# A change to a kernel

A Trainium2 kernel in raw Bass. Each change is traced through the code before it is run; then its result is given, and at the end why.

## The inputs

From the reference program:

~~~python
D_MODEL = 1024
BATCH = 1
SEQ = 2048
DEPTH = 1
DEC_BATCH = 8
DEC_SEQ = 8
PAST_LEN = 4096
PAGE_SIZE = 128
N_MIXERS = 4
W_GRP = D_MODEL // N_MIXERS
D_IN = 9 * W_GRP
LRU_HEADS = 4
LRU_HD = W_GRP // LRU_HEADS
LRU_CONV = 4
LRU_C = 8.0
SCONV_W = 3
S5_CH = 16
S5_GROUPS = W_GRP // S5_CH
S5_STATE = 64
ATT_HEADS = 4
HEAD_DIM = W_GRP // ATT_HEADS
PATTERNS = ((128, 1), (512, 4), (2048, 16))
MAX_WINDOW = 2048
Q_BLK = 128
REL_BUCKETS = 32
REL_MAX_DIST = 2048
N_GROUPS = 4
EXP_PER_GROUP = 8
N_EXPERTS = N_GROUPS * EXP_PER_GROUP
TOP_K = 2
D_EXPERT = 512
MOE_BLK = 128
EPS = 1e-6
NEG = -1e30
kernel_name = 'hybrid_parallel_groups_decode_step'
~~~

The reference program's inputs, by name, type and shape:

~~~text
x_prompt: float32 [1, 2048, 1024]
x_sample: float32 [8, 8, 1024]
c_prompt: float32 [1, 1024]
c_sample: float32 [8, 1024]
state_lru_h: float32 [1, 8, 256]
state_lru_conv: float32 [1, 8, 3, 256]
state_sconv: float32 [1, 8, 2, 256]
state_s5_re: float32 [1, 8, 16, 64]
state_s5_im: float32 [1, 8, 16, 64]
cache_win_k: float32 [1, 8, 2048, 4, 64]
cache_win_v: float32 [1, 8, 2048, 4, 64]
rel_bias: float32 [32, 4]
mod_w: float32 [1, 1024, 6144]
mod_b: float32 [1, 6144]
norm_mix: float32 [1, 1024]
norm_ffn: float32 [1, 1024]
w_in: float32 [1, 1024, 2304]
lru_conv_w: float32 [1, 4, 256]
lru_conv_b: float32 [1, 256]
lru_wa: float32 [1, 4, 64, 64]
lru_ba: float32 [1, 256]
lru_wx: float32 [1, 4, 64, 64]
lru_bx: float32 [1, 256]
lru_lambda: float32 [1, 256]
sconv_w: float32 [1, 3, 256]
s5_log_dt: float32 [1, 16]
s5_a_re: float32 [1, 16, 64]
s5_a_im: float32 [1, 16, 64]
s5_b_re: float32 [1, 16, 64, 16]
s5_b_im: float32 [1, 16, 64, 16]
s5_c_re: float32 [1, 16, 16, 64]
s5_c_im: float32 [1, 16, 16, 64]
s5_d: float32 [1, 256]
s5_glu_w: float32 [1, 256, 512]
s5_glu_b: float32 [1, 512]
q_norm: float32 [1, 64]
k_norm: float32 [1, 64]
out_norm: float32 [1, 1024]
w_out: float32 [1, 1024, 1024]
router_g_w: float32 [1, 1024, 4]
router_g_b: float32 [1, 4]
router_e_w: float32 [1, 1024, 32]
router_e_b: float32 [1, 32]
moe_w_gate: float32 [1, 32, 1024, 512]
moe_w_up: float32 [1, 32, 1024, 512]
moe_w_down: float32 [1, 32, 512, 1024]
~~~

## The kernel

This version passes the check below. Parts that the changes do not touch are left out, as marked.

~~~python
from contextlib import ExitStack
import numpy as np
import concourse.bass as bass
from concourse import mybir
F32 = mybir.dt.float32
I32 = mybir.dt.int32
ALU = mybir.AluOpType
ACT = mybir.ActivationFunctionType
AX = mybir.AxisListType
P = 128
D = 1024
KT = D // P
TP = 2048
NB, NS = 8, 8
T = TP + NB * NS
W = 256
NT = -(-T // P)
# ... lines 18 to 23 left out
GH = 8
# ... lines 25 to 37 left out
L2 = 640
L3 = 2064
GRP, EPG, NE = 4, 8, 32
MOEB = 256
NBLK = (2 * T + NE * (MOEB - 1)) // MOEB
# ... lines 43 to 48 stand in the diff
DE = 512
FIRST = ["c_silu", "glu_done", "glu_gelu", "glu_y", "h_ready", "hs_ready", "ld_modw0", "ld_modw1",
         "ld_modw2", "ld_modw3", "ld_qkvw", "ld_s5", "ld_vec", "ld_gatew", "ld_wz0", "ld_wz1", "ld_wz2",
         "ld_x0", "ld_x1", "ld_x2", "ld_x3", "ld_x4", "lru_par", "lru_y", "lru_w", "lru_h", "lru_g", "mixer_done", "modT_mm",
         "modT_ready", "mod_mm", "mod_row", "mx_free0", "mx_free1", "mx_free2", "mx_free3", "mx_free4", "mx_full", "norm1_mm",
# ... lines 54 to 56 left out
SECOND = ["att_exp", "att_max", "att_o", "att_pT", "att_ptA", "att_ptV", "att_pv", "att_s", "comb_done", "dest_ready", "gu_mm",
          "h2T_mm", "h2T_ready", "h2_ready", "h2_stored", "hT_mm", "hT_ready", "h_ready2", "lg_free", "lg_mm", "mrg_d",
          "mrg_e", "mrg_o", "mrg_sqrt", "mrg_ss", "odT_mm", "odT_ready", "prj_free", "prj_mm", "qb_ready",
          "route_const", "route_done", "rt_e", "rt_mm", "rt_oh", "rt_x", "silu", "smp_exp", "smp_max", "smp_o", "smp_pT",
          "smp_pt", "smp_pv", "smp_s", "tok_copied", "w_loads", "x1_ready", "x1_sqrt", "x1_ss", "x1_var", "xT_mm", "xtA", "xtV",
          "yA", "yV", "y_mm", "tab_mm", "tab_done",
# ... lines 63 to 71 left out
def build(nc, A, O):
    with ExitStack() as ctx:
        sems = {}
        def S(name):
            name = AGAIN.get(name, name)
            if name not in sems:
                sems[name] = ctx.enter_context(nc.semaphore(name))
            return sems[name]
        def linker(eng, name):
            count = [0]
            def link(ins):
                count[0] += 1
                ins.then_inc(S(name), 1)
                eng.wait_ge(S(name), count[0])
# ... lines 86 to 88 left out
        def take(n, at=None):
            if at is None:
                at = top[0]
                top[0] += n
            assert at + n <= 53200, (at, n)
            return arena[:, at:at + n]
        bank = [ctx.enter_context(nc.psum_tensor(f"bank{i}", [P, 512], F32)) for i in range(8)]
# ... lines 96 to 183 left out
        wg = take(2 * 4096).rearrange("p (s k n) -> p s k n", s=2, k=KT)
        wu = take(2 * 4096).rearrange("p (s k n) -> p s k n", s=2, k=KT)
        wd = take(2 * 4096).rearrange("p (s k n) -> p s k n", s=2, k=4)
        xg = take(2 * 1024).rearrange("p (s d) -> p s d", s=2)
# ... lines 188 to 197 stand in the diff
        bexp = take(NBLK).bitcast(I32)
        used = take(NSUB).bitcast(I32)
        zero_i = take(NPAIR).bitcast(I32)
        rt = [take(NT * 32).rearrange("p (i e) -> p i e", i=NT) for _ in range(6)]
        rs = take(NT * 8 * 3).rearrange("p (n i e) -> p n i e", n=3, i=NT)
# ... lines 203 to 208 left out
        io_i = rs.rearrange("p n i e -> p (n i e)")[:, 0:32].bitcast(I32)
        sub_i = rs.rearrange("p n i e -> p (n i e)")[:, 32:32 + NSUB].bitcast(I32)
# ... lines 211 to 237 left out
        tok_d = dram("tok_d", (NSLOT, 1), I32)
# ... lines 239 to 245 left out
        SCHEDULE += [("row", i) for i in range(NT + 3)]
# ... lines 247 to 287 left out
        def flag(eng, b):
            return eng.value_load(used[0:1, bass.ds(b, 1)], min_val=0, max_val=1)
        def if_used(eng, u, work, signals):
            if u is None:
                work()
                return
            with eng.If(u > 0):
                work()
            with eng.Else():
                for name, before, n in signals:
                    if not (isinstance(before, int) and before == 0):
                        eng.wait_ge(S(name), before)
                    eng.sem_inc(S(name), n)
        def groups(eng, body, signals):
            body(0)
            with eng.Fori(1, LAST) as it:
                if_used(eng, flag(eng, it * 8), lambda: body(it), signals(it))
            if_used(eng, flag(eng, LAST * 8), lambda: body(LAST), signals(LAST))
# ... lines 306 to 316 left out
        def _(sp):
# ... lines 318 to 356 left out
            def bar(step, n):
                if n == 1:
                    for q in range(2):
                        sp.wait_ge(S(f"st_k{q}"), 16 * (9 - q))
                    sp.wait_ge(S("st_qkT"), 16 * NT)
                    sp.wait_ge(S("st_zero_ye"), 16 * 12)
                barrier(sp)(step, n)
            def tab(step):
# ... lines 365 to 381 left out
                for h in range(4):
                    sp.dma_start(t1[:, h, :], bass.AP(tensor=sk1_d.tensor, offset=h * P * L1 + 127, ap=[[L1 - 1, P], [1, 256]])).then_inc(S("ld_t1"), 16)
                    sp.dma_start(t2[:, h, :], bass.AP(tensor=sk2_d.tensor, offset=h * P * L2 + 127, ap=[[L2 - 1, P], [1, 512]])).then_inc(S("ld_t1"), 16)
# ... lines 385 to 447 left out
            def moe(step):
                sp.wait_ge(S("route_done"), 1)
                parts = (("wg", "gu_mm", wg), ("wu", "gu_mm", wu), ("wd", "y_mm", wd))
                def block_(it, s, u):
                    b = it * 8 + 4 * s
                    e = sp.value_load(bexp[0:1, bass.ds(it * 2 + s, 1)], min_val=0, max_val=NE - 1)
                    def work():
                        for name, used_by, w in parts:
                            if not isinstance(it, int) or it > 0:
                                sp.wait_ge(S(used_by), b - 4)
                            sp.dma_start(w[:, s].rearrange("p k n -> p (k n)"),
                                         A[name][bass.ds(e, 1)].rearrange("o p n -> (o p) n")).then_inc(S(f"ld_{name}{s}"), 16)
                    if_used(sp, u, work, [(f"ld_{name}{s}", it * 16, 16) for name, used_by, w in parts])
                def body(it):
# ... lines 462 to 464 left out
            def comb(step):
# ... lines 466 to 478 left out
                for q in range(4):
                    sp.wait_ge(S(f"st_out{q}"), 16 * len(range(q, NT, 4)))
# ... lines 481 to 487 left out
        def _(pool):
# ... lines 489 to 500 left out
            def lru(step, j):
# ... lines 502 to 508 left out
                hh, cc = buf[7 + j], buf[0]
                rows = slice(j * P, j * P + P)
                pool.dma_start(O["p_lru_h"][rows], buf[1][:, TP - 1:TP], allow_slow_non_contiguous=True).then_inc(S("st_mix"), 16)
# ... lines 512 to 555 left out
            def out(step):
                row = {"outA": 0, "outB": 2, "outC": 4}[step[0]]
                pool.wait_ge(S("out_normed"), OUTN[step[0]])
                for j in range(2):
                    pool.dma_start(mix_d[row + j], buf[3 + j][:, 0:T]).then_inc(S("st_mixd"), 16)
# ... lines 561 to 565 left out
            def route(step):
                link(pool.memset(zero_i, 0))
                link(pool.iota(tids, pattern=[[P, NT]], base=0, channel_multiplier=1))
                link(pool.iota(io_i, pattern=[[1, 32]], base=-64, channel_multiplier=0))
                link(pool.iota(sub_i, pattern=[[HB, NSUB]], base=0, channel_multiplier=0))
                link(pool.memset(tri, 1.0))
                link(pool.affine_select(out=tri, in_=tri, compare_op=ALU.is_gt, fill=0.0, base=0, pattern=[[1, P]], channel_multiplier=-1))
                pool.dma_start(tok_d.rearrange("(p b) o -> p (b o)", p=P), zero_i).then_inc(S("st_zero"), 16)
                pool.sem_inc(S("route_const"), 1)
                pool.wait_ge(S("st_zero"), 16)
                pool.wait_ge(S("dest_ready"), 1)
# ... lines 577 to 586 stand in the diff
            def moe(step):
                def pair(it, q):
                    b, s = it * 4 + q, q % 2
                    if not (isinstance(b, int) and b < 2):
                        pool.wait_ge(S("xT_mm"), 2 * b - 2)
                        pool.sem_inc(S("xg_turn"), 1)
                        pool.wait_ge(S(f"ld_xg{s}"), it * 32 + 16 * (q // 2))
                    pool.tensor_copy(tokc[:, s:s + 1], toks[:, bass.ds(b, 1)]).then_inc(S("tok_copied"), 1)
                    pool.wait_ge(S("tok_copied"), b + 1)
                    pool.sem_inc(S("xg_turn"), 1)
                    pool.indirect_dma_start(out=xg[:, s], out_offset=None, in_=h2_d,
                                            in_offset=bass.IndirectOffsetOnAxis(ap=tokc[:, s:s + 1], axis=0)).then_inc(S(f"ld_xg{s}"), 16)
# ... lines 599 to 601 left out
                def body(it):
                    for q in range(4):
                        pair(it, q)
                groups(pool, body, lambda it: [("tok_copied", it * 4, 4)])
            def comb(step):
                for q in range(NT):
# ... lines 608 to 610 left out
                    for k in range(2):
                        pool.indirect_dma_start(out=cy[0:r, q % 4, k], out_offset=None, in_=ye_d,
                                                in_offset=bass.IndirectOffsetOnAxis(ap=dest[0:r, q, k:k + 1], axis=0)).then_inc(S(f"ld_cy{q % 4}"), 16)
# ... lines 614 to 616 left out
        def _(act):
            link = linker(act, "act_own")
            def mod(step):
                act.wait_ge(S("ld_vec"), 16 * 5)
                link(act.activation(cS, cT, ACT.Silu))
# ... lines 622 to 628 left out
            def s5par(step):
# ... lines 630 to 634 left out
                link(act.activation(s5p[:, 13], s5p[:, 4], ACT.Exp, scale=float(CL)))
# ... lines 636 to 708 left out
            def out(step):
                act.wait_ge(S("mixer_done"), ORD[step])
                for j in range(2):
                    link(act.activation(buf[j][:, 0:T], buf[7 + j][:, 0:T], ACT.Square))
                act.sem_inc(S("out_sq"), 1)
                act.wait_ge(S("out_var"), OUTN[step[0]])
                link(act.activation(buf[2][:, 0:T], buf[2][:, 0:T], ACT.Sqrt))
                act.sem_inc(S("out_sqrt"), 1)
# ... lines 717 to 731 left out
                    act.sem_inc(S("qk_sqrt"), 1)
# ... lines 733 to 740 left out
                    act.sem_inc(S("qkT_ready"), 1)
            def bar(step, n):
# ... lines 743 to 745 left out
                if n == 4:
                    for q in range(2):
                        act.wait_ge(S(f"st_ye{q}"), 32 * NSUB // 2)
# ... lines 749 to 789 left out
            def mrg(i):
                r = rows(i)
                if i < NT - 1:
# ... lines 793 to 824 left out
            def route(step):
                act.wait_ge(S("rt_x"), 1)
                link(act.activation(rs[:, 0, :, 0:4], rs[:, 0, :, 0:4], ACT.Exp))
                link(act.activation(rs[:, 1, :, 0], rs[:, 1, :, 0], ACT.Exp))
                act.sem_inc(S("rt_e"), 1)
            def moe(step):
                act.wait_ge(S("route_done"), 1)
                def xt_half(p, s, u):
                    def work():
# ... lines 834 to 873 stand in the diff
                 "row": parts((nrm, 2), (mrg, 0), (logits, 3), (turned, 2)), "route": route, "moe": moe})
        @block.vector
        def _(dve):
            link = linker(dve, "dve_own")
            TT, STT, TS = dve.tensor_tensor, dve.scalar_tensor_tensor, dve.tensor_scalar
            def bc(ap, w):
                return ap.unsqueeze(2).broadcast_to([ap.shape[0], ap.shape[1], w])
            def s5par(step):
                ar, ai, ldt, stp, ex, ang, mag, co, si, abr, abi, zr, zi, m8, t1, t2 = (s5p[:, n] for n in range(16))
                BX, BY, CX, CY = (s5b[:, n] for n in range(4))
# ... lines 884 to 888 left out
                def reduce_angle(dst, shift):
                    link(TS(dst, ang, shift, None, ALU.add))
                    link(TS(mag, dst, float(0.5 / np.pi), 12582912.0, ALU.mult, ALU.add))
                    link(TS(mag, mag, 12582912.0, None, ALU.subtract))
                    link(STT(dst, mag, -6.28125, dst, ALU.mult, ALU.add))
                    link(STT(dst, mag, float(-(2 * np.pi - 6.28125)), dst, ALU.mult, ALU.add))
                    link(TS(dst, dst, 3.1415925, -3.1415925, ALU.min, ALU.max))
                reduce_angle(t1, 0.0)
                reduce_angle(t2, float(np.pi / 2))
                lam = V("lam")
                link(TS(sm[:, 0:2], lam, -1.0, None, ALU.mult))
# ... lines 900 to 903 left out
                link(TS(sm[:, 6:8], y, 2.0, None, ALU.add))
# ... lines 905 to 907 left out
                link(TS(sm[:, 12:14], sm[:, 10:12], 0.0, 1.0 / 17, ALU.mult, ALU.add))
                for q in (15, 13, 11, 9, 7, 5, 3, 1):
                    link(TT(sm[:, 12:14], sm[:, 12:14], sm[:, 10:12], ALU.mult))
                    link(TS(sm[:, 12:14], sm[:, 12:14], 1.0 / q, None, ALU.add))
                link(TT(sm[:, 12:14], sm[:, 12:14], sm[:, 6:8], ALU.mult))
                link(TS(sm[:, 12:14], sm[:, 12:14], 2.0, None, ALU.mult))
                link(STT(sm[:, 12:14], sm[:, 0:2], 0.0, sm[:, 12:14], ALU.max, ALU.add))
                link(TS(sm[:, 8:10], sm[:, 12:14], -4.0, None, ALU.mult))
# ... lines 916 to 922 left out
                link(STT(zr, abr, 1.0, ar, ALU.subtract, ALU.mult))
# ... lines 924 to 1037 left out
            def s5prep(step, j):
                X, Y, CX, CY = (s5b[:, n, GH * j:GH * j + GH] for n in range(4))
                gs = slice(GH * j, GH * j + GH)
# ... lines 1041 to 1068 left out
            def s5(step, j):
                gs = slice(GH * j, GH * j + GH)
# ... lines 1071 to 1136 left out
            def out(step):
                row = {"outA": 0, "outB": 2, "outC": 4}[step[0]]
                for c, (t0, w) in enumerate(CHUNKS):
                    n = base[step] + c
                    dve.wait_ge(S("mx_full"), n + 1)
                    link(TS(buf[2][:, t0:t0 + w], mx(n)[:, 0:w], 1.0 / W, EPS, ALU.mult, ALU.add))
                    dve.sem_inc(S(f"mx_free{n % RB}"), 1)
                dve.sem_inc(S("out_var"), 1)
                dve.wait_ge(S("out_sqrt"), OUTN[step[0]])
                link(dve.reciprocal(buf[2][:, 0:T], buf[2][:, 0:T]))
                for j in range(2):
                    link(STT(buf[3 + j][:, 0:T], buf[7 + j][:, 0:T], V("out_norm", row + j), buf[2][:, 0:T], ALU.mult, ALU.mult))
                dve.sem_inc(S("out_normed"), 1)
                dve.wait_ge(S("st_mixd"), 32 * OUTN[step[0]])
                dve.sem_inc(S("mixer_done"), 1)
# ... lines 1152 to 1172 left out
            def att(step):
# ... lines 1174 to 1196 left out
                def outs(u):
                    if u % 4 == 3:
                        bk = u // 4
                        dve.wait_ge(S("att_pv"), u + 1)
                        link(dve.tensor_copy(ost[:, bk % 2, :, 0:64], bank[4 + bk % 2][:, 0:256].rearrange("p (h c) -> p h c", h=4)))
                        dve.sem_inc(S("att_o"), 1)
# ... lines 1203 to 1309 left out
            def route(step):
                g, e = lg[:, :, 0:4], lg[:, :, 4:36]
                link(dve.memset(hh[HB:P], 0.0))
                link(dve.memset(lg[64:128, NT - 1], 0.0))
# ... lines 1314 to 1316 left out
                it4 = io32[:, 0:4].unsqueeze(1).broadcast_to([P, NT, 4])
                it32 = io32.unsqueeze(1).broadcast_to([P, NT, 32])
                m1, m2, gx = rs[:, 2, :, 0], rs[:, 2, :, 1], rs[:, 0, :, 0:4]
                oh1, oh2, em, t, R, tot = rt
                one4 = rs[:, 2, :, 4:8]
                def first_max(dst, src, mx_, iota, tmp, w):
                    link(dve.tensor_reduce(mx_, src, AX.X, ALU.max))
                    link(TT(tmp, src, bc(mx_, w), ALU.is_equal))
                    link(TT(tmp, tmp, iota, ALU.mult))
                    link(dve.tensor_reduce(rs[:, 2, :, 2], tmp, AX.X, ALU.min))
                    link(TT(dst, iota, bc(rs[:, 2, :, 2], w), ALU.is_equal))
                first_max(one4, g, m1, it4, gx, 4)
                link(TT(gx, g, bc(m1, 4), ALU.subtract))
                link(TS(rs[:, 1, :, 4:8], one4, 1e30, -1e30, ALU.mult, ALU.add))
                for q in range(4):
                    link(TT(em[:, :, 8 * q:8 * q + 8], e[:, :, 8 * q:8 * q + 8], bc(rs[:, 1, :, 4 + q], 8), ALU.add))
                first_max(oh1, em, m1, it32, t, 32)
                link(STT(em, oh1, -2e30, em, ALU.mult, ALU.add))
                first_max(oh2, em, m2, it32, t, 32)
                link(TT(rs[:, 1, :, 0], m2, m1, ALU.subtract))
                dve.sem_inc(S("rt_x"), 1)
                link(dve.memset(oh1[64:128, NT - 1], 0.0))
                link(dve.memset(oh2[64:128, NT - 1], 0.0))
# ... lines 1340 to 1350 left out
                for i in range(NT):
                    link(TT(R[:, i], R[:, i], cnt, ALU.add))
                    link(TT(cnt, cnt, tot[:, i], ALU.add))
                link(TS(pad, cnt, 1.0 / MOEB, (MOEB - 1.0) / MOEB - (MOEB - 1.0) / (2 * MOEB), ALU.mult, ALU.add))
                link(TS(pad, pad, 12582912.0, None, ALU.add))
                link(TS(pad, pad, 12582912.0, float(MOEB), ALU.subtract, ALU.mult))
                link(dve.tensor_tensor_scan(ends, on, pad, 0.0, ALU.mult, ALU.add))
                link(TT(bs, ends, pad, ALU.subtract))
# ... lines 1359 to 1367 stand in the diff
                first = bc(sub4[:, :, 0], 32)
                link(TT(cmpc[0:1], over(ends), first, ALU.is_le))
                link(dve.tensor_reduce(zsum[0:1], cmpc[0:1], AX.X, ALU.add))
                link(TS(zsum[0:1], zsum[0:1], float(NE - 1), None, ALU.min))
                link(dve.tensor_copy(bexp[0:1], zsum[0:1]))
                link(TT(cnt, cnt, bs, ALU.add))
                link(TT(cmpb[0:1], over(bs), first, ALU.is_le))
                link(TT(cmpb[0:1], cmpb[0:1], cmpc[0:1], ALU.subtract))
                link(TT(cmpb[0:1], cmpb[0:1], over(cnt), ALU.mult))
                link(dve.tensor_reduce(zsum[0:1], cmpb[0:1], AX.X, ALU.add))
# ... lines 1378 to 1381 left out
                gp, ex, p1 = rs[:, 2, :, 0], rs[:, 1, :, 0], rs[:, 1, :, 1]
                link(dve.tensor_reduce(gp, gx, AX.X, ALU.add))
                link(dve.reciprocal(gp, gp))
                link(TS(p1, ex, 1.0, None, ALU.add))
                link(dve.reciprocal(p1, p1))
                link(TT(gate[:, :, 0], p1, gp, ALU.mult))
                link(TT(gate[:, :, 1], gate[:, :, 0], ex, ALU.mult))
            def moe(step):
                def xt_half(p, s, u):
                    def work():
# ... lines 1392 to 1434 stand in the diff
                    r = rows(q)
                    g = g2r[0:r, int(q == NT - 1)]
                    dve.wait_ge(S(f"ld_cy{q % 4}"), 32 * (q // 4 + 1))
                    dve.wait_ge(S(f"ld_cx{q % 4}"), 16 * (q // 4 + 1))
                    y1, y2 = cy[0:r, q % 4, 0], cy[0:r, q % 4, 1]
                    link(TS(y1, y1, gate[0:r, q, 0:1], None, ALU.mult))
                    link(STT(y1, y2, gate[0:r, q, 1:2], y1, ALU.mult, ALU.add))
# ... lines 1442 to 1448 left out
        def _(pe):
            mm = pe.matmul
            def mod(step):
                pe.wait_ge(S("ones_ready"), 1)
                pe.wait_ge(S("c_silu"), 1)
                for n in range(12):
# ... lines 1455 to 1458 left out
                    for k in range(KT):
                        mm(o, cS[:, k, :], modw[:, n % 4, k, :], start=(k == 0), stop=False)
                    mm(o, ones[0:1, 0:9], modb[0:1, n * 512:(n + 1) * 512], start=False, stop=True).then_inc(S("mod_mm"), 1)
# ... lines 1462 to 1465 left out
            def norm1(step):
                for c, (t0, w) in enumerate(CHUNKS):
                    if c:
                        pe.wait_ge(S("norm1_var"), c)
                    for k in range(KT):
                        n = c * KT + k
                        pe.wait_ge(S("norm1_sq"), n + 1)
                        mm(bank[0][:, 0:w], ones, sq1[:, n % 2, 0:w], start=(k == 0), stop=(k == KT - 1)).then_inc(S("norm1_mm"), 1)
            def z(step, i):
# ... lines 1475 to 1479 left out
                for c, (t0, w) in enumerate(CHUNKS):
# ... lines 1481 to 1483 left out
                    for k in range(KT):
                        ins = mm(bank[n % 2][:, 0:w], wz[:, i % 3, k, :], hT[:, k, t0:t0 + w], start=(k == 0), stop=(k == KT - 1))
                    ins.then_inc(S("z_mm"), 1)
            def lru(step, j):
                pe.wait_ge(S("lru_y"), j + 1)
                pe.wait_ge(S("ld_gatew"), 16)
                for q in range(2):
                    for c, (t0, w) in enumerate(CHUNKS):
                        n = base[step] + 5 * q + c
                        mx_take(pe, n)
                        mm(mx(n)[:, 0:w], gatew[:, 2 * q + j, :], buf[1][:, t0:t0 + w], start=True, stop=True).then_inc(S("mx_full"), 1)
# ... lines 1495 to 1512 left out
            def s5(step, j):
# ... lines 1514 to 1519 left out
                for g in range(GH):
                    for q, e in enumerate((emat, emat2)):
                        n = b0 + 2 * g + q
                        mx_take(pe, n)
                        mm(mx(n)[:, 0:NC], e[:, g, :], ub[:, g, :], start=True, stop=True).then_inc(S("mx_full"), 1)
                pe.wait_ge(S("s5_g"), j + 1)
                for q in range(4):
                    n = b0 + 16 + q
                    mx_take(pe, n)
                    mm(mx(n), jmat, gg[:, 2 * q:2 * q + 2, :], start=True, stop=True).then_inc(S("mx_full"), 1)
                n = b0 + 20
                mx_take(pe, n)
                mm(mx(n)[:, 0:64], jmat, hb[:, :, NCP:NC], start=True, stop=True).then_inc(S("mx_full"), 1)
                pe.wait_ge(S("s5_h"), j + 1)
                pe.wait_ge(S("toep_ready"), 16 * CL * (j + 1))
                for g in range(GH):
# ... lines 1536 to 1538 left out
                    mm(mx(n)[:, 0:NC], ff[:, g, 1:CL + 1, :], hb[:, g, :], start=False, stop=True).then_inc(S("mx_full"), 1)
# ... lines 1540 to 1550 left out
            def out(step):
                pe.wait_ge(S("out_sq"), OUTN[step[0]])
                for c, (t0, w) in enumerate(CHUNKS):
                    n = base[step] + c
                    mx_take(pe, n)
                    for j in range(2):
                        ins = mm(mx(n)[:, 0:w], ones, buf[j][:, t0:t0 + w], start=(j == 0), stop=(j == 1))
                    ins.then_inc(S("mx_full"), 1)
# ... lines 1559 to 1581 left out
            def tab(step):
                pe.wait_ge(S("ld_tab"), 32)
                for c in range(7):
                    w = min(512, L1 + L2 + L3 - 512 * c)
                    mm(bank[c][0:4, 0:w], rbx[0:33], tabc[0:33, 512 * c:512 * c + w], start=True, stop=True).then_inc(S("tab_mm"), 1)
            def att(step):
# ... lines 1588 to 1590 left out
                def scores(u):
# ... lines 1592 to 1596 left out
                    mm(bank[u % 2][:, 0:128 * len(vt)], qkT[rr, h // 2, q], qkT[rr, 2 + h // 2, k], start=True, stop=True).then_inc(S("att_s"), 1)
                def turn(u):
                    vt = BLOCKS[u // 4][4]
                    pe.wait_ge(S("att_exp"), u + 1)
                    if u >= 2:
                        pe.wait_ge(S("att_ptA" if u % 2 else "att_ptV"), u // 2)
                    for c in range(len(vt)):
                        ins = pe.transpose(bank[2 + u % 2][:, c * P:(c + 1) * P], pp[:, u % 4, c * P:(c + 1) * P], ident)
                    ins.then_inc(S("att_pT"), 1)
# ... lines 1606 to 1623 left out
            def smp(step):
# ... lines 1625 to 1627 left out
                for hf in range(2):
                    for b4 in range(4):
# ... lines 1630 to 1634 left out
                        for c, (c0, w) in enumerate(((0, 512), (512, 512), (1024, 256))):
                            for hp in range(2):
                                mm(bank[c][rr, 0:w], qb[:, b, hp, :], kc[:, b % 2, hp, c0:c0 + w], start=(hp == 0), stop=(hp == 1),
                                   tile_position=(0, 32 * b4))
# ... lines 1639 to 1654 left out
                    for b4 in range(4):
# ... lines 1656 to 1660 left out
                        mm(bank[6][rr, 0:256], spt[0:8, 10, rr], vn[0:8, b], start=False, stop=True,
                           tile_position=(0, 32 * b4)).then_inc(S("smp_pv"), 1)
# ... lines 1663 to 1670 left out
            def prj(i):
# ... lines 1672 to 1675 left out
                for q in range(2):
                    if i:
                        pe.wait_ge(S("prj_free"), 2 * i - 1 + q)
                    for k in range(KT):
                        l = mixl[:, i % 3, k, 0:r] if k < 6 else odt[:, i % 2, k - 6, 0:r]
                        ins = mm(bank[q][0:r], l, wo[:, k, 512 * q:512 * q + 512], start=(k == 0), stop=(k == KT - 1))
# ... lines 1682 to 1692 left out
            def logits(i):
# ... lines 1694 to 1697 left out
                for k in range(KT):
                    mm(bank[5][0:r, 0:36], h2T[:, i % 2, k, 0:r], rw[:, k, :], start=(k == 0), stop=False)
                mm(bank[5][0:r, 0:36], ones[0:1, 0:r], rb[0:1, :], start=False, stop=True).then_inc(S("lg_mm"), 1)
            def route(step):
# ... lines 1702 to 1704 left out
                mm(bank[0][:, :], tri, mf[:, 0:512], start=True, stop=True)
                mm(bank[1][:, 0:32], tri, mf[:, 512:544], start=True, stop=True)
                mm(bank[2][:, :], ones, mf[:, 0:512], start=True, stop=True)
                mm(bank[3][:, 0:32], ones, mf[:, 512:544], start=True, stop=True).then_inc(S("rt_mm"), 1)
            def moe(step):
                pe.wait_ge(S("route_done"), 1)
                def turn(it, m, u):
                    s = m % 2
                    x = xg[:, s].rearrange("p (q k) -> p k q", k=KT)
                    def work():
                        pe.wait_ge(S(f"ld_xg{s}"), it * 32 + 16 * (m // 2) + 16)
                        for h in range(2):
                            for k in range(4):
# ... lines 1718 to 1777 stand in the diff
def _bucket(n):
    n = np.asarray(n).astype(np.int32)
    nf = np.maximum(n, 1).astype(np.float32)
    large = 16 + (np.log(nf / 16) / np.log(2048 / 16) * 16).astype(np.int32)
    return np.where(n < 16, n, np.minimum(large, BK - 1)).astype(np.int32)
def _table_constants():
# ... lines 1784 to 1790 left out
    for d, n in ((d1, near(d1) * 1), (d2, mid(d2) * 1 + far(d2)), (d3, near(d3) * 1 + mid(d3) + far(d3))):
        oh = (np.arange(BK)[:, None] == _bucket(np.clip(d, 0, None))[None]) * (n > 0)
        add = np.where(n > 0, np.log(np.maximum(n, 1)), NEG)
        out.append(np.concatenate([oh, add[None]], axis=0))
    return np.concatenate(out, axis=1).astype(np.float32)
# ... lines 1796 to 1802 left out
def layout(i):
    f = {}
    x = np.concatenate([i["x_prompt"][0], i["x_sample"].reshape(NB * NS, D)], axis=0)
    f["xT"] = x.T.reshape(KT, P, T).transpose(1, 0, 2)
    c = np.concatenate([i["c_prompt"], i["c_sample"]], axis=0)
# ... lines 1808 to 1813 left out
    two = lambda v: np.asarray(v)[0].reshape(-1, 2, P).transpose(2, 1, 0).reshape(P, -1)
    half = lambda v: np.asarray(v)[0].reshape(2, P).T
    vec = [_columns(i["norm_mix"][0]), two(i["lru_conv_w"]), half(i["lru_conv_b"]), half(i["lru_ba"]), half(i["lru_bx"]),
           half(i["lru_lambda"]), two(i["sconv_w"]), half(i["s5_d"]), _columns(i["s5_glu_b"][0]), _columns(i["out_norm"][0]),
# ... lines 1818 to 1821 left out
    f["vec"] = np.concatenate(vec, axis=1)
# ... lines 1823 to 1880 left out
~~~

## The check

Each version is built for the chip and then run in the instruction-level simulator with its race detector on. The run must end, and the outputs must be finite and agree with the reference within bounds. A version can fail by a data race, a semaphore race, a deadlock, NaN or inf, wrong values, a read of memory that it has not written, or a refusal by the build. The simulator fills memory that was never written with NaN and refuses most reads of bytes that still belong to an earlier tile.

## Change 1, to the kernel above

~~~diff
--- before.py
+++ after.py
@@ -43,6 +43,7 @@
 NPAIR = 2 * NBLK
 NSUB = 4 * NBLK
 HB = 64
+HALF = (slice(0, HB), slice(HB, P))
 NSLOT = NBLK * MOEB
 LAST = NBLK // 2 - 1
 assert NBLK % 2 == 0
@@ -188,10 +189,12 @@
         xgT = take(2 * 1024).rearrange("p (s k t) -> p s k t", s=2, k=KT)
         gs = take(512)
         hh = take(512)
-        hhT = take(512).rearrange("p (s k t) -> p s k t", s=2, k=4)
+        hhT = take(1024).rearrange("p (s k t) -> p s k t", s=2, k=4)
         yb = take(2 * 512).rearrange("p (s d) -> p s d", s=2)
         dest = take(NT * 2).bitcast(I32).rearrange("p (i k) -> p i k", k=2)
         gate = take(NT * 2).rearrange("p (i k) -> p i k", k=2)
+        tdst = take(NT * 2).bitcast(I32).rearrange("p (i k) -> p i k", k=2)
+        slot = take(3 * NT * 2).rearrange("p (n i k) -> p n i k", n=3, k=2)
         tids = take(NT).bitcast(I32)
         toks = take(NPAIR).bitcast(I32)
         tokc = take(2).bitcast(I32)
@@ -577,10 +580,10 @@
                 for i in range(NT):
                     r = rows(i)
                     for k in range(2):
-                        pool.indirect_dma_start(out=tok_d, out_offset=bass.IndirectOffsetOnAxis(ap=dest[0:r, i, k:k + 1], axis=0),
+                        pool.indirect_dma_start(out=tok_d, out_offset=bass.IndirectOffsetOnAxis(ap=tdst[0:r, i, k:k + 1], axis=0),
                                                 in_=tids[0:r, i:i + 1], in_offset=None).then_inc(S("st_tok"), 16)
                 pool.wait_ge(S("st_tok"), 16 * 2 * NT)
-                pool.dma_start(toks, tok_d.rearrange("(b p) o -> p (b o)", p=P), allow_slow_non_contiguous=True).then_inc(S("ld_toks"), 16)
+                pool.dma_start(toks, tok_d.rearrange("(p b) o -> p (b o)", p=P)).then_inc(S("ld_toks"), 16)
                 pool.wait_ge(S("ld_toks"), 16)
                 pool.wait_ge(S("h2_stored"), 1)
                 pool.wait_ge(S("route_done"), 1)
@@ -834,40 +837,51 @@
                         act.wait_ge(S("xT_mm"), p * 2 + 2)
                         act.copy(xgT[:, s, 4:8], bank[1][:, :].rearrange("p (k t) -> p k t", k=4)).then_inc(S("xtA"), 1)
                     if_used(act, u, work, [("xtA", p, 1)])
-                def silu(b, n, u):
+                def silu(n, s, u):
+                    b = n * 2 + s
                     def work():
                         act.wait_ge(S("gu_mm"), b + 1)
-                        if not (isinstance(b, int) and b == 0):
-                            act.wait_ge(S("h_ready2"), b)
-                        act.activation(gs[0:HB], bank[2 + n % 2][HB:P, :], ACT.Silu).then_inc(S("silu"), 1)
+                        if not (isinstance(n, int) and n == 0):
+                            act.wait_ge(S("h_ready2"), b - 1)
+                        act.activation(gs[HALF[s]], bank[2 + s][HALF[1 - s], :], ACT.Silu).then_inc(S("silu"), 1)
                     if_used(act, u, work, [("silu", b, 1)])
-                def out(it, q, u):
-                    b, s = it * 8 + q, q % 2
-                    stored = it * 128 + 32 * (q // 2)
+                def out(n, s, u):
+                    b = n * 2 + s
                     def work():
                         act.wait_ge(S("y_mm"), b + 1)
-                        if not (isinstance(b, int) and b < 2):
-                            act.wait_ge(S(f"st_ye{s}"), stored)
+                        if not (isinstance(n, int) and n == 0):
+                            act.wait_ge(S(f"st_ye{s}"), n * 32)
                         act.copy(yb[HB:P, s], bank[4 + s][HB:P, :]).then_inc(S("yA"), 1)
                         act.wait_ge(S("yA"), b + 1)
                         act.dma_start(ye_d[bass.ds(b * HB, HB), 512:1024], yb[HB:P, s]).then_inc(S(f"st_ye{s}"), 16)
                         act.wait_ge(S("yV"), b + 1)
                         act.dma_start(ye_d[bass.ds(b * HB, HB), 0:512], yb[0:HB, s]).then_inc(S(f"st_ye{s}"), 16)
-                    if_used(act, u, work, [("yA", b, 1), (f"st_ye{s}", stored, 32)])
+                    if_used(act, u, work, [("yA", b, 1), (f"st_ye{s}", n * 32, 32)])
+                def unit(n, first, ahead, before):
+                    own, two = (None if first else flag(act, n * 2)), flag(act, n * 2 + 1)
+                    def halves():
+                        silu(n, 0, None)
+                        silu(n, 1, two)
+                    if_used(act, own, halves, [("silu", n * 2, 2)])
+                    if ahead is not None:
+                        xt_half(n + 2, ahead, flag(act, n * 2 + 4))
+                    if before is not None:
+                        outs(n - 1, *before)
+                    return own, two
+                def outs(n, own, two):
+                    def halves():
+                        out(n, 0, None)
+                        out(n, 1, two)
+                    if_used(act, own, halves, [("yA", n * 2, 2), ("st_ye0", n * 32, 32), ("st_ye1", n * 32, 32)])
                 def body(it):
                     last = isinstance(it, int) and it == LAST
-                    for q in range(8):
-                        b = it * 8 + q
-                        if not (last and q == 7):
-                            silu(b + 1, q + 1, flag(act, b + 1))
-                        if q % 2 == 0 and not (last and q == 6):
-                            xt_half(it * 4 + q // 2 + 1, (q // 2 + 1) % 2, flag(act, b + 2))
-                        if q:
-                            out(it, q - 1, flag(act, b - 1))
-                    out(it, 7, flag(act, it * 8 + 7))
+                    before = None
+                    for q in range(4):
+                        before = unit(it * 4 + q, q == 0, None if last and q >= 2 else q % 2, before)
+                    outs(it * 4 + 3, *before)
                 xt_half(0, 0, None)
-                silu(0, 0, None)
-                groups(act, body, lambda it: [("silu", it * 8 + 1, 8), ("xtA", it * 4 + 1, 4), ("yA", it * 8, 8),
+                xt_half(1, 1, flag(act, 2))
+                groups(act, body, lambda it: [("silu", it * 8, 8), ("xtA", it * 4 + 2, 4), ("yA", it * 8, 8),
                                               ("st_ye0", it * 128, 128), ("st_ye1", it * 128, 128)])
             run({"mod": mod, "s5par": s5par, "norm1": norm1, "z": z, "A": lru, "s5": s5, "glu": glu,
                  "outA": out, "outB": out, "outC": out, "qkv": qkv, "bar": bar, "tab": tab, "att": att, "smp": smp,
@@ -1359,9 +1373,15 @@
                 link(TT(R, R, bs.unsqueeze(1).broadcast_to([P, NT, 32]), ALU.add))
                 for k, oh in enumerate((oh1, oh2)):
                     link(TT(t, oh, R, ALU.mult))
-                    link(dve.tensor_reduce(rs[:, 2, :, 2], t, AX.X, ALU.add))
-                    link(dve.tensor_copy(dest[:, :, k], rs[:, 2, :, 2]))
+                    link(dve.tensor_reduce(slot[:, 0, :, k], t, AX.X, ALU.add))
+                flat = slot.rearrange("p n i k -> p n (i k)")
+                link(TS(flat[:, 1], flat[:, 0], 1.0 / P, -(P - 1.0) / (2 * P), ALU.mult, ALU.add))
+                link(TS(flat[:, 1], flat[:, 1], 12582912.0, None, ALU.add))
+                link(TS(flat[:, 1], flat[:, 1], 12582912.0, None, ALU.subtract))
+                link(TS(flat[:, 2], flat[:, 0], float(NPAIR), None, ALU.mult))
+                link(STT(tdst.rearrange("p i k -> p (i k)"), flat[:, 1], 1.0 - P * NPAIR, flat[:, 2], ALU.mult, ALU.add))
                 dve.sem_inc(S("dest_ready"), 1)
+                link(dve.tensor_copy(dest, slot[:, 0]))
                 def over(ap):
                     return ap[0:1].unsqueeze(1).broadcast_to([1, NBLK, 32])
                 sub4 = sub0[0:1].rearrange("p (b q) -> p b q", q=4)
@@ -1392,43 +1412,55 @@
                         dve.wait_ge(S("xT_mm"), p * 2 + 1)
                         dve.tensor_copy(xgT[:, s, 0:4], bank[0][:, :].rearrange("p (k t) -> p k t", k=4)).then_inc(S("xtV"), 1)
                     if_used(dve, u, work, [("xtV", p, 1)])
-                def hidden(b, n, u):
+                def hidden(n, s, u):
+                    b = n * 2 + s
                     def work():
                         dve.wait_ge(S("silu"), b + 1)
-                        if not (isinstance(b, int) and b == 0):
-                            dve.wait_ge(S("hT_mm"), b)
-                        TT(hh[0:HB], gs[0:HB], bank[2 + n % 2][0:HB, :], ALU.mult).then_inc(S("h_ready2"), 1)
+                        if not (isinstance(n, int) and n == 0):
+                            dve.wait_ge(S("hT_mm"), n)
+                        TT(hh[HALF[s]], gs[HALF[s]], bank[2 + s][HALF[s], :], ALU.mult).then_inc(S("h_ready2"), 1)
                     if_used(dve, u, work, [("h_ready2", b, 1)])
-                def hturned(b, n, u):
+                def hturned(n, m, u):
                     def work():
-                        dve.wait_ge(S("hT_mm"), b + 1)
-                        if not (isinstance(b, int) and b < 2):
-                            dve.wait_ge(S("y_mm"), b - 1)
-                        dve.tensor_copy(hhT[:, n % 2], bank[6][:, :].rearrange("p (k t) -> p k t", k=4)[:, :, 0:HB]).then_inc(S("hT_ready"), 1)
-                    if_used(dve, u, work, [("hT_ready", b, 1)])
-                def out(it, q, u):
-                    b, s = it * 8 + q, q % 2
+                        dve.wait_ge(S("hT_mm"), n + 1)
+                        if not (isinstance(n, int) and n < 2):
+                            dve.wait_ge(S("y_mm"), n * 2 - 2)
+                        dve.tensor_copy(hhT[:, m], bank[6][:, :].rearrange("p (k t) -> p k t", k=4)).then_inc(S("hT_ready"), 1)
+                    if_used(dve, u, work, [("hT_ready", n, 1)])
+                def out(n, s, u):
+                    b = n * 2 + s
                     def work():
                         dve.wait_ge(S("y_mm"), b + 1)
-                        if not (isinstance(b, int) and b < 2):
-                            dve.wait_ge(S(f"st_ye{s}"), it * 128 + 32 * (q // 2))
+                        if not (isinstance(n, int) and n == 0):
+                            dve.wait_ge(S(f"st_ye{s}"), n * 32)
                         dve.tensor_copy(yb[0:HB, s], bank[4 + s][0:HB, :]).then_inc(S("yV"), 1)
                     if_used(dve, u, work, [("yV", b, 1)])
+                def outs(n, own, two):
+                    def halves():
+                        out(n, 0, None)
+                        out(n, 1, two)
+                    if_used(dve, own, halves, [("yV", n * 2, 2)])
+                def unit(n, m, first, ahead, before):
+                    own, two = (None if first else flag(dve, n * 2)), flag(dve, n * 2 + 1)
+                    def halves():
+                        hidden(n, 0, None)
+                        hidden(n, 1, two)
+                    if_used(dve, own, halves, [("h_ready2", n * 2, 2)])
+                    if ahead is not None:
+                        xt_half(n + 2, ahead, flag(dve, n * 2 + 4))
+                    if before is not None:
+                        outs(n - 1, *before)
+                    hturned(n, m, own)
+                    return own, two
                 def body(it):
                     last = isinstance(it, int) and it == LAST
-                    for q in range(8):
-                        b = it * 8 + q
-                        hturned(b, q, None if q == 0 else flag(dve, b))
-                        if q % 2 == 0 and not (last and q == 6):
-                            xt_half(it * 4 + q // 2 + 1, (q // 2 + 1) % 2, flag(dve, b + 2))
-                        if not (last and q == 7):
-                            hidden(b + 1, q + 1, flag(dve, b + 1))
-                        if q:
-                            out(it, q - 1, flag(dve, b - 1))
-                    out(it, 7, flag(dve, it * 8 + 7))
+                    before = None
+                    for q in range(4):
+                        before = unit(it * 4 + q, q % 2, q == 0, None if last and q >= 2 else q % 2, before)
+                    outs(it * 4 + 3, *before)
                 xt_half(0, 0, None)
-                hidden(0, 0, None)
-                groups(dve, body, lambda it: [("hT_ready", it * 8, 8), ("xtV", it * 4 + 1, 4), ("h_ready2", it * 8 + 1, 8), ("yV", it * 8, 8)])
+                xt_half(1, 1, flag(dve, 2))
+                groups(dve, body, lambda it: [("h_ready2", it * 8, 8), ("xtV", it * 4 + 2, 4), ("yV", it * 8, 8), ("hT_ready", it * 4, 4)])
             def comb(step):
                 dve.wait_ge(S("ld_g2"), 16 * 9)
                 for q in range(NT):
@@ -1718,60 +1750,75 @@
                                 ins = pe.transpose(bank[h][:, k * P:(k + 1) * P], x[:, 4 * h + k, :], ident)
                             ins.then_inc(S("xT_mm"), 1)
                     if_used(pe, u, work, [("xT_mm", (it * 4 + m) * 2, 2)])
-                def up(it, q, u):
-                    b, n, ws, s = it * 8 + q, q % 2, q // 4, (q // 2) % 2
-                    t = slice(HB * n, HB * n + HB)
+                def up(n, q, s, u):
+                    b, ws, t = n * 2 + s, q // 2, HALF[s]
                     def work():
-                        pe.wait_ge(S("xtA"), it * 4 + q // 2 + 1)
-                        pe.wait_ge(S("xtV"), it * 4 + q // 2 + 1)
-                        for name in ("wg", "wu"):
-                            pe.wait_ge(S(f"ld_{name}{ws}"), it * 16 + 16)
-                        if not (isinstance(b, int) and b < 2):
+                        if not (isinstance(n, int) and n == 0):
                             pe.wait_ge(S("h_ready2"), b - 1)
                         for k in range(KT):
-                            mm(bank[2 + n][HB:P, :], xgT[:, s, k, t], wg[:, ws, k, :], start=(k == 0), stop=(k == KT - 1), tile_position=(0, HB))
-                            ins = mm(bank[2 + n][0:HB, :], xgT[:, s, k, t], wu[:, ws, k, :], start=(k == 0), stop=(k == KT - 1), tile_position=(0, 0))
+                            mm(bank[2 + s][HALF[1 - s], :], xgT[:, q % 2, k, t], wg[:, ws, k, :], start=(k == 0), stop=(k == KT - 1),
+                               tile_position=(0, HB * (1 - s)))
+                            ins = mm(bank[2 + s][HALF[s], :], xgT[:, q % 2, k, t], wu[:, ws, k, :], start=(k == 0), stop=(k == KT - 1),
+                                     tile_position=(0, HB * s))
                         ins.then_inc(S("gu_mm"), 1)
                     if_used(pe, u, work, [("gu_mm", b, 1)])
-                def hturn(b, u):
+                def hturn(n, u):
                     def work():
                         hq = hh.rearrange("p (q k) -> p k q", k=4)
-                        pe.wait_ge(S("h_ready2"), b + 1)
-                        if not (isinstance(b, int) and b == 0):
-                            pe.wait_ge(S("hT_ready"), b)
+                        pe.wait_ge(S("h_ready2"), n * 2 + 2)
+                        if not (isinstance(n, int) and n == 0):
+                            pe.wait_ge(S("hT_ready"), n)
                         for k in range(4):
                             ins = pe.transpose(bank[6][:, k * P:(k + 1) * P], hq[:, k, :], ident)
                         ins.then_inc(S("hT_mm"), 1)
-                    if_used(pe, u, work, [("hT_mm", b, 1)])
-                def down(it, q, u):
-                    b, n, ws = it * 8 + q, q % 2, q // 4
+                    if_used(pe, u, work, [("hT_mm", n, 1)])
+                def down(n, q, s, u):
+                    b, ws = n * 2 + s, q // 2
                     def work():
-                        pe.wait_ge(S("hT_ready"), b + 1)
-                        pe.wait_ge(S(f"ld_wd{ws}"), it * 16 + 16)
-                        if not (isinstance(b, int) and b < 2):
+                        if not (isinstance(n, int) and n == 0):
                             pe.wait_ge(S("yA"), b - 1)
                             pe.wait_ge(S("yV"), b - 1)
                         for k in range(4):
-                            mm(bank[4 + n][0:HB, :], hhT[:, n, k, :], wd[:, ws, k, 0:512], start=(k == 0), stop=(k == 3), tile_position=(0, 0))
-                            ins = mm(bank[4 + n][HB:P, :], hhT[:, n, k, :], wd[:, ws, k, 512:1024], start=(k == 0), stop=(k == 3), tile_position=(0, HB))
+                            mm(bank[4 + s][0:HB, :], hhT[:, q % 2, k, HALF[s]], wd[:, ws, k, 0:512], start=(k == 0), stop=(k == 3),
+                               tile_position=(0, 0))
+                            ins = mm(bank[4 + s][HB:P, :], hhT[:, q % 2, k, HALF[s]], wd[:, ws, k, 512:1024], start=(k == 0), stop=(k == 3),
+                                     tile_position=(0, HB))
                         ins.then_inc(S("y_mm"), 1)
                     if_used(pe, u, work, [("y_mm", b, 1)])
+                def downs(it, q, own, two):
+                    n = it * 4 + q
+                    def halves():
+                        pe.wait_ge(S("hT_ready"), n + 1)
+                        pe.wait_ge(S(f"ld_wd{q // 2}"), it * 16 + 16)
+                        down(n, q, 0, None)
+                        down(n, q, 1, two)
+                    if_used(pe, own, halves, [("y_mm", n * 2, 2)])
+                def unit(it, q, ahead, before):
+                    n = it * 4 + q
+                    own, two = (None if q == 0 else flag(pe, n * 2)), flag(pe, n * 2 + 1)
+                    def halves():
+                        pe.wait_ge(S("xtA"), n + 1)
+                        pe.wait_ge(S("xtV"), n + 1)
+                        for name in ("wg", "wu"):
+                            pe.wait_ge(S(f"ld_{name}{q // 2}"), it * 16 + 16)
+                        up(n, q, 0, None)
+                        up(n, q, 1, two)
+                    if_used(pe, own, halves, [("gu_mm", n * 2, 2)])
+                    if ahead:
+                        turn(*((it, q + 2) if q < 2 else (it + 1, q - 2)), flag(pe, n * 2 + 4))
+                    if before is not None:
+                        downs(it, q - 1, *before)
+                    hturn(n, own)
+                    return own, two
                 def body(it):
                     last = isinstance(it, int) and it == LAST
-                    for q in range(8):
-                        b = it * 8 + q
-                        if not (last and q == 7):
-                            up(*((it, q + 1) if q < 7 else (it + 1, 0)), flag(pe, b + 1))
-                        hturn(b, None if q == 0 else flag(pe, b))
-                        if q % 2 == 0 and not (last and q == 6):
-                            turn(*((it, q // 2 + 1) if q < 6 else (it + 1, 0)), flag(pe, b + 2))
-                        if q:
-                            down(it, q - 1, flag(pe, b - 1))
-                    down(it, 7, flag(pe, it * 8 + 7))
+                    before = None
+                    for q in range(4):
+                        before = unit(it, q, not (last and q >= 2), before)
+                    downs(it, 3, *before)
                 turn(0, 0, None)
-                up(0, 0, None)
-                groups(pe, body, lambda it: [("gu_mm", it * 8 + 1, 8), ("hT_mm", it * 8, 8),
-                                             ("xT_mm", it * 8 + 2, 8), ("y_mm", it * 8, 8)])
+                turn(0, 1, flag(pe, 2))
+                groups(pe, body, lambda it: [("gu_mm", it * 8, 8), ("hT_mm", it * 4, 4), ("xT_mm", it * 8 + 4, 8), ("y_mm", it * 8, 8)])
             run({"mod": mod, "norm1": norm1, "z": z, "A": lru, "s5prep": s5prep, "s5": s5, "glu": glu,
                  "outA": out, "outB": out, "outC": out, "qkv": qkv, "bar": barrier(pe), "tab": tab, "att": att, "smp": smp,
                  "row": parts((prj, 1), (logits, 3), (mrg, 0), (turn_h2, 2)), "route": route, "moe": moe})
~~~

### Trace

1. The diff in order, no verdict.
 - Constants: `HALF` names partitions 0:64 and 64:128.
 - Arena: `hhT` goes from 512 to 1024 words; `tdst` and `slot` are new.
 - Pool route: the token scatter goes through `tdst`, and `toks` is loaded with `"(p b) o -> p (b o)"`.
 - ACT moe: `silu`, `out`, `unit`, `outs` per pair n and half s; banks 2 to 5, `gs`, `yb`; `xt_half` runs two pairs ahead.
 - DVE route: slot arithmetic into `tdst`; `dest` is written after `dest_ready`.
 - DVE moe: `hidden`, `hturned` once per pair, `out`, `unit`; `hT_ready` counts pairs.
 - PE moe: `up`, `hturn`, `down`, `downs`, `unit`; `turn` runs two pairs ahead; `hT_mm` counts pairs.

2. Space and sizes. NBLK = (4224 + 8160)//256 = 48, NPAIR = 96, NSUB = 192, NSLOT = 12288, LAST = 23. The arena grows by 512 + 34 + 102 = 648 words. The total cannot be formed because many `take` calls are left out.

3. Does `tdst` point at the right row? With d = 128f + r, `flat[:, 1]` is d/128 - 127/256, so it lies from f - 0.496 to f + 0.496. Adding and subtracting 12582912 gives f. Then f·(1 - 12288) + 96d = 96r + f. Products stay near 1.18 million, below 2^24, so fp32 is exact. Loading `tok_d` as `(p b)` puts entry 96r + f at partition r, column f, which is what `toks[:, b]` for pair b needs. The zero fill uses all of `tok_d`. Each arithmetic step is linked, and `dest_ready` is raised after `tdst` is complete. `dest` is first read in comb, behind the routing work and the moe. The routing change is consistent.

4. Gate and up halves. For s=0 the gate lands in bank 2 partitions 64:128 and up in 0:64. For s=1 the gate lands in bank 3 0:64 and up in 64:128. `silu` reads `bank[2 + s][HALF[1 - s], :]` and `hidden` reads `bank[2 + s][HALF[s], :]`; both match. `tile_position` columns 64·(1-s) and 64·s equal the output starts. The two open accumulation groups of a bank are in different quadrants, which the Trainium skill's PSUM page calls independent. The DVE product has one PSUM operand, so it is legal.

5. Reuse of `gs`, `hh`, banks 2 and 3. `silu(n, s)` waits h_ready2 >= 2n+s-1, which is the count that `hidden(n-1, s)` reaches. For n=1: 1 and 2. `up` uses the same count. `hidden` waits hT_mm >= n, so the transpose of n-1 has read `hh`. With an unused second half, `hh[64:128]` holds the memset zeros or older finite values, and its product is not used. Those lines hold.

6. Bank 6, `hhT`, banks 4 and 5. `hturn(n)` waits hT_ready >= n, so the copy of n-1 is out. `hturned(n)` waits y_mm >= 2n-2, reached when pair n-2 has both downs. At n=4 that is 6, the total after pairs 0 to 2. `down(n, s)` waits yA and yV >= 2n+s-1, the evacuation of the same bank for pair n-1. These close.

7. Counters across groups. After `body(0)`, PE has turned pairs 0 to 5, so xT_mm = 12, equal to `it * 8 + 4` at it=1. xtA and xtV are 6 = `it * 4 + 2`. hT_mm is 4, gu_mm 8, y_mm 8. In a middle trip it=10: xT_mm 84, xtA 42, hT_ready 40. At it=23 the final units stop turning at q >= 2, so pair 95 is last. SP's weight waits `b - 4` refer to gu_mm and y_mm, still counted per half. No missing increment appears.

8. Is `xgT[:, n % 2]` free when `xt_half(n+2)` writes it? It waits xT_mm >= 2(n+2)+1 or +2. Those increments come from transposes issued after both `up(n)` halves. The Trainium skill's TensorE page says MATMULs start and complete in program order, so the reads are over. This destination is safe.

9. Are PSUM banks 0 and 1 free when the next `turn` writes them? The whole of `turn` is visible: the numbering from `def moe` runs without a gap to line 1718. Its only wait is `pe.wait_ge(S(f"ld_xg{s}"), it * 32 + 16 * (m // 2) + 16)`. It writes `bank[h]` with h in 0, 1 for every pair, so the banks are not doubled by slot. The readers are `dve.tensor_copy(xgT[:, s, 0:4], bank[0]...)` and `act.copy(xgT[:, s, 4:8], bank[1]...)`.

10. In the old order, `turn(p+1)` followed `up(2p+1)`, which waited xtA and xtV >= p+1. That meant pair p's copies had finished. The protection sat in `up`, not in `turn`.

11. New start. PE issues `turn(0, 0, None)` and directly `turn(0, 1, flag(pe, 2))`. The second waits only ld_xg1 >= 16. Could Pool's gather carry the order? For b < 2, `pair` skips its xT_mm wait, and nothing in it waits for xtA or xtV. So when subblock 2 is used, PE may write bank 0 as soon as the gather lands, while DVE's copy of pair 0 waits only xT_mm >= 1. Nothing orders the two.

12. Steady state. In unit n, PE waits xtA and xtV >= n+1, covering the copies of pair n. Then `turn(n+2)` rewrites banks 0 and 1, which hold pair n+1. Those copies raise xtA and xtV to n+2, and this is awaited only in unit n+1. Example n=4: waits are 5, the required count is 6.

13. Does another wait carry it? `up(n, 1)` waits h_ready2 >= 2n, from `hidden(n-1, 1)`. On DVE, `unit(n-1)` issues `hidden` before `xt_half(n+1)`, so that count does not cover the copy. `hturn(n-1)` waits hT_ready >= n-1, from `hturned(n-2)`, also earlier. `downs(n-2)` waits hT_ready >= n-1 too, no later. ACT's `xt_half(n+1)` likewise follows its silu(n-1), and for q > 0 PE's wait on yA comes from older outputs. Pool's gather of n+2 waits xT_mm >= 2n+2, the transposes of pair n, not the copies of n+1. In units with q > 0 no chain exists.

14. Is the case reached? It needs two consecutive used pairs. 4224 assignments over 32 experts average 132, above 128. Hence at least one expert has more than 128 rows, which uses a second pair in its 256-row block. Pairs n and n+1 of that block are consecutive and used. `turn(n+1)` runs in unit n-1, or at the start for n=0. If n > 0, PE reaches it having waited xtA/xtV >= n only, and pair n's copies need n+1. The averaging argument makes the unordered accesses present on any routing.

15. Weighing. The slot arithmetic, per-half counts and `hhT` doubling trace correctly, and no build refusal or hang is visible; the arena total stays unseen. The forecast is a race on PSUM banks 0 and 1: PE's transposes of the next pair against the DVE and ACT evacuation of the previous one, possible as early as `turn(0, 1)`. Wrong values could follow on unlucky timing, but the race detector should report the missing order first.

Verdict before the run: it fails with a data race (chance of passing: 5 in 100).

### Result

The version failed with a data race.

~~~text
PsumBankConflict: PSUM bank conflict (core 0): PE WRITE(bank0) and the earlier DVE READ(bank0) both use PSUM bank 0, partitions 0-31, and nothing orders them: the earlier instruction is DVE instruction #1722 and engine PE is only synchronized with DVE instructions through #1715.
Prior Instruction I-10108 : DVE TensorCopy wait:S[qk_sqrt]>=1 out=[dt.float32@arena_set+28889:[[53200, 128], [1, 512]]] in=[dt.float32@bank0_set:[[512, 128], [1, 512]]]  update:S[qkT_ready]++1
Current Instruction I-15172 :  PE Matmult wait:S[ld_xg1]>=16 out=[dt.float32@bank0_set:[[512, 128], [1, 128]]] in=[dt.float32@arena_set:[[53200, 128], [1, 128]], dt.float32@arena_set+27865:[[53200, 128], [8, 128]]] start_tensor_calc=True stop_tensor_calc=True is_transpose=True tile_size=(128, 128) tile_position=(0, 0) 
~~~

## Trying a fix

Step 11: I-15172, waiting only `ld_xg1` >= 16, is `turn(0, 1)`; I-10108, DVE #1722, is pair 0's bank 0 copy, with `xT_mm` and `xtV` likely reusing `qk_sqrt` and `qkT_ready`. PE knows DVE through #1715. Turning p needs both counts >= p, wherever it is called.

~~~diff
--- before.py
+++ after.py
@@ -1745,4 +1745,8 @@
                     x = xg[:, s].rearrange("p (q k) -> p k q", k=KT)
                     def work():
+                        p = it * 4 + m
+                        if not (isinstance(p, int) and p == 0):
+                            pe.wait_ge(S("xtA"), p)
+                            pe.wait_ge(S("xtV"), p)
                         pe.wait_ge(S(f"ld_xg{s}"), it * 32 + 16 * (m // 2) + 16)
                         for h in range(2):
~~~

Turning pair p now follows both copies of pair p-1, at the start and in every trip. In unit n the count is n+2, raised by `xt_half(n+1)` in unit n-1 on ACT and DVE, which needs nothing later from PE, so no cycle forms. Skipped pairs still count. No space is added. The remaining risk is a second fault hidden behind this one: the arena total or an order in the new halves. Chance of passing: 85 in 100.

The patched version passed the check.

The pass confirms that both waits order the next transposes after the evacuations, at the start and in later trips; the patched version was not run on a chip. The patch cures the fault and gives up the unsafe overlap. It orders slightly more than each bank needs: both waits stand before the loop over `h`, so the transposes into bank 0 also wait for ACT's copy out of bank 1. The waits could also stand at the callers, before `turn(0, 1)` and before the `turn` in `unit`.

## Why change 1 failed

The deciding rule is the check's demand for order between two engines on one PSUM bank and quadrant. The Trainium skill's PSUM page adds that a TensorE write meeting a VectorE read there raises an error and mostly spoils the read. Formerly `up`, placed before the next `turn`, held that order. Results on a chip could be wrong when timing lets the two meet, or when the write lands first (not run).

The trace in hindsight. The forecast was right, and step 11 decided it. Recounted: NBLK 48, 648 extra words, xT_mm 12 and xtA 6 after `body(0)`, and 5 against 6 at n=4 all hold. Step 14 assumes that `used`, computed in left-out lines, marks the second pair of a crowded block; the message shows the transpose of pair 1 present, but does not test the later pairs. Step 12's steady-state gap is the same fault, and the patched version closes it with the same waits. Its passing run also settles step 2's open arena total and supports the routing arithmetic of step 3.

To carry over. When a software pipeline is deepened, recount for each shared PSUM bank whether the next write still follows a wait for the last evacuation; doubling the SBUF destination does not double the bank, and the old protection may have stood in a different stage.
